# A change to a kernel

A Trainium2 kernel in Tile. Each change is traced through the code before it is run; then its result is given, and at the end why.

## The inputs

From the reference program:

~~~python
D_MODEL = 1024
BATCH = 1
SEQ = 512
DEPTH = 2
N_MIXERS = 2
EPS = 1e-6
LRU_WIDTH = 1280
LRU_BLOCKS = 10
LRU_BLOCK_W = LRU_WIDTH // LRU_BLOCKS
LRU_CONV = 4
LRU_C = 8.0
N_HEADS = 16
HEAD_DIM = 64
N_KV = 4
GROUP = N_HEADS // N_KV
N_BRANCH = 3
CMP_BLOCK = 32
CMP_STRIDE = 16
CMP_HIDDEN = 256
SEL_BLOCK = 64
N_SELECT = 8
WINDOW = 512
Q_BLOCK = 64
FORCED_BONUS = 1e4
NEG = -1e30
Q_COLS = N_HEADS * HEAD_DIM
KV_COLS = 2 * N_KV * HEAD_DIM
NSA_IN = Q_COLS + N_BRANCH * KV_COLS + N_BRANCH * N_HEADS
D_FF = 3072
FFN_CONV = 3
kernel_name = "hybrid_rglru_nsa_convffn"
_drawn_inputs = setup_inputs
def setup_inputs(seed: int = 0) -> dict:
    key = jax.random.key(seed)
    ks = iter(jax.random.split(key, 32))
    n_a = len(range(0, DEPTH, N_MIXERS))
    n_b = len(range(1, DEPTH, N_MIXERS))
    def nrm(shape, scale):
        return jax.random.normal(next(ks), shape, jnp.float32) * scale
    def gain(shape):
        return 1.0 + nrm(shape, 0.05)
    x = nrm((BATCH, SEQ, D_MODEL), 1.0)
    lru_norm_g = gain((n_a, D_MODEL))
    lru_w_in = nrm((n_a, D_MODEL, 2 * LRU_WIDTH), D_MODEL ** -0.5)
    lru_conv_w = nrm((n_a, LRU_CONV, LRU_WIDTH), LRU_CONV ** -0.5)
    lru_conv_b = nrm((n_a, LRU_WIDTH), 0.02)
    lru_gate_w = nrm((n_a, 2, LRU_BLOCKS, LRU_BLOCK_W, LRU_BLOCK_W), LRU_BLOCK_W ** -0.5)
    lru_gate_b = nrm((n_a, 2, LRU_WIDTH), 0.1)
    a_c = jax.random.uniform(next(ks), (n_a, LRU_WIDTH), jnp.float32, 0.9, 0.999)
    s = a_c ** (1.0 / LRU_C)
    lru_a_param = jnp.log(s) - jnp.log1p(-s)
    lru_w_out = nrm((n_a, LRU_WIDTH, D_MODEL), LRU_WIDTH ** -0.5)
    nsa_norm_g = gain((n_b, D_MODEL))
    nsa_w_in = nrm((n_b, D_MODEL, NSA_IN), D_MODEL ** -0.5)
    nsa_cmp_pos = nrm((n_b, 2, CMP_BLOCK, HEAD_DIM), 0.1)
    nsa_cmp_w1 = nrm((n_b, 2, CMP_BLOCK * HEAD_DIM, CMP_HIDDEN), (CMP_BLOCK * HEAD_DIM) ** -0.5)
    nsa_cmp_b1 = nrm((n_b, 2, CMP_HIDDEN), 0.02)
    nsa_cmp_w2 = nrm((n_b, 2, CMP_HIDDEN, HEAD_DIM), CMP_HIDDEN ** -0.5)
    nsa_w_out = nrm((n_b, Q_COLS, D_MODEL), Q_COLS ** -0.5)
    ffn_norm_g = gain((DEPTH, D_MODEL))
    ffn_w_in = nrm((DEPTH, D_MODEL, 2 * D_FF), D_MODEL ** -0.5)
    ffn_conv_w = nrm((DEPTH, FFN_CONV, D_FF), FFN_CONV ** -0.5)
    ffn_conv_b = nrm((DEPTH, D_FF), 0.02)
    ffn_w_out = nrm((DEPTH, D_FF, D_MODEL), D_FF ** -0.5)
    final_norm_g = gain((D_MODEL,))
    return {"x": x, "lru_norm_g": lru_norm_g, "lru_w_in": lru_w_in, "lru_conv_w": lru_conv_w,
            "lru_conv_b": lru_conv_b, "lru_gate_w": lru_gate_w, "lru_gate_b": lru_gate_b,
            "lru_a_param": lru_a_param, "lru_w_out": lru_w_out, "nsa_norm_g": nsa_norm_g,
            "nsa_w_in": nsa_w_in, "nsa_cmp_pos": nsa_cmp_pos, "nsa_cmp_w1": nsa_cmp_w1,
            "nsa_cmp_b1": nsa_cmp_b1, "nsa_cmp_w2": nsa_cmp_w2, "nsa_w_out": nsa_w_out,
            "ffn_norm_g": ffn_norm_g, "ffn_w_in": ffn_w_in, "ffn_conv_w": ffn_conv_w,
            "ffn_conv_b": ffn_conv_b, "ffn_w_out": ffn_w_out, "final_norm_g": final_norm_g}
def setup_inputs(seed=0):
    import zlib
    import numpy as np
    out = dict(_drawn_inputs(seed))
    spreads = {}
    factors = {'lru_gate_b': 3.014, 'nsa_norm_g': 2.73, 'nsa_cmp_b1': 8.0, 'ffn_conv_b': 3.863}
    for name, (base, spread) in spreads.items():
        noise = np.random.default_rng([zlib.crc32(name.encode()), seed]).standard_normal(out[name].shape)
        drawn = base * np.exp(spread * noise) if base else spread * noise
        out[name] = __import__('jax').numpy.asarray(drawn.astype(out[name].dtype))
    for name, factor in factors.items():
        out[name] = (out[name] * factor).astype(out[name].dtype)
    return out
~~~

## The kernel

This version passes the check below. Parts that the changes do not touch are left out, as marked.

~~~python
from contextlib import ExitStack
import numpy as np
import concourse.bass as bass
import concourse.bacc as bacc
import concourse.tile as tile
from concourse import mybir
from concourse.bass_utils import run_bass_kernel_spmd
F32 = mybir.dt.float32
F32R = mybir.dt.float32r
AF = mybir.ActivationFunctionType
ALU = mybir.AluOpType
AX = mybir.AxisListType
NEG = -1e30
NT = 512
KD = 8
# ... lines 16 to 22 stand in the diff
SLOPE = [2.0 ** (-0.5 * (h + 1)) for h in range(16)]
P_LRUG, P_NSAG, P_FFNG, P_FING = 0, 8, 16, 32
P_CW, P_CB, P_GB, P_AP = 40, 80, 90, 110
# ... lines 26 to 33 stand in the diff
    c[:, C_ID:C_ID + 128] = np.eye(128)
    d = np.arange(512)[None] - 384 - p
    c[:, C_D:C_D + 512] = np.where(d <= 0, d, NEG)
    for i in range(4):
        t = 128 * i + p
        j = np.arange(32)[None]
        dd = np.where((16 * j + 31 <= t) & (j < 31), 16 * j + 15.5 - t, NEG)
        c[:, C_DC + 32 * i:C_DC + 32 * i + 32] = dd
    for m in range(8):
        c[:64, C_SC + m] = 0.125 / SLOPE[2 * m]
# ... lines 44 to 49 stand in the diff
        self.ctx, self.tc, self.a, self.stages = ctx, tc, a, stages
        self.nc = tc.nc
        nc = self.nc
        self.T, self.V, self.S, self.G = nc.tensor, nc.vector, nc.scalar, nc.gpsimd
        ep = lambda **k: ctx.enter_context(tc.tile_pool(**k))
# ... lines 55 to 61 stand in the diff
            gw = lambda n: (a["lru_gate"][n], 256, True)
            for n in range(NB):
                w.append((a["lru_in"][n], 1024, True))
                w.append((a["lru_in"][NB + n], 1024, True))
                if n > 0:
                    w.append(gw(n - 1))
            oa = [(a["lru_oa"][m], 128 * KA, True) for m in range(KD)]
            ob = [(a["lru_ob"][m], 128 * (NB - KA), True) for m in range(KD)]
            w += [gw(NB - 1)] + oa[:DEF] + ob[:DEF]
            for m in range(DEF, KD):
                w += [oa[m], ob[m]]
        for l in range(2):
            if l == 1 and "nsa" in self.stages:
                w += self.nsa_plan()
            if f"ffn{l}" in self.stages:
                for f in range(NF):
                    w.append((a["ffn_in"][l, f], 1024, True))
                    w.append((a["ffn_in"][l, NF + f], 1024, True))
                for m in range(KD):
                    for c in range(3):
                        w.append((a["ffn_out"][l, m, c], 1024, True))
        self.ws, self.wi, self.wd, self.wsp = w, 0, 0, 0
        self.wraw, self.wt = {}, {}
    def _dma(self, i):
        src, n, sp = self.ws[i]
        raw = self.wp.tile([128, 1024], F32, name="wraw", bufs=2)
        self.nc.sync.dma_start(raw[:, :n], src)
        self.wraw[i] = raw
    def _split(self, i):
        src, n, sp = self.ws[i]
        raw = self.wraw.pop(i)
# ... lines 93 to 95 left out
        hi = self.wp.tile([128, 1024], F32R, name="whi", bufs=3)
        lo = self.wp.tile([128, 1024], F32R, name="wlo", bufs=3)
# ... lines 98 to 100 left out
    def w(self):
        i = self.wi
        self.wi += 1
        while self.wd < min(i + DMA, len(self.ws)):
            self._dma(self.wd)
            self.wd += 1
        while self.wsp < min(i + 1 + SPL, len(self.ws)):
            with self.tc.high_priority(offset=HP):
                self._split(self.wsp)
            self.wsp += 1
        return self.wt.pop(i)
    def mm3(self, ps, wh, wl, xh, xl, first, last):
        mm = self.T.matmul
        mm(ps, wh, xh, start=first, stop=False)
        mm(ps, wh, xl, start=False, stop=False)
        mm(ps, wl, xh, start=False, stop=last)
    def proj(self, ps, w, xs, ks, nk=KD, M=128, off=0):
        hi, lo = w
        for j, k in enumerate(ks):
            xh, xl = xs[k]
            sl = slice(j * M, (j + 1) * M)
            self.mm3(ps, hi[:, sl], lo[:, sl], xh, xl, k == 0, k == nk - 1)
    def tact(self, out, in_, func, **k):
        ins = self.S.activation(out, in_, func, **k)
        ins = getattr(ins, "ins", ins)
        grp = {AF.Tanh: AF.Sigmoid}.get(func, func)
        if grp == self.tgrp:
            deps = self.tins[:1]
        else:
            deps, self.tins, self.tgrp = self.tins, [], grp
        for d in deps:
            self.tc.add_manual_dep(ins, d, mybir.DependencyInfo(
                mybir.DependencyClass.NoSync, mybir.DependencyReason.DATA), reason="table order")
        self.tins.append(ins.name)
    def norm_begin(self, gcol):
        self.gcol = gcol
        self.ssum = self.np_.tile([128, NT], F32, name="ssum", bufs=1)
        self.xs = [None] * KD
# ... lines 139 to 142 left out
    def norm_split(self, k):
        x = self.x[k]
        g = self.prm[:, self.gcol + k:self.gcol + k + 1]
        xh = self.cp.tile([128, NT], F32R, name=f"xh{k}")
        xl = self.cp.tile([128, NT], F32R, name=f"xl{k}")
        self.S.activation(xh, x, AF.Copy, scale=g)
        self.V.scalar_tensor_tensor(xl, x, g, xh.bitcast(F32), op0=ALU.mult, op1=ALU.subtract)
        self.xs[k] = (xh, xl)
    def norm_sq(self, k):
        x = self.x[k]
        if k == 0:
            self.S.activation(self.ssum, x, AF.Square)
        else:
# ... lines 156 to 175 stand in the diff
        self.rbc = self.np_.tile([128, NT], F32, name="rbc", bufs=1)
        self.S.activation(self.rbc, ps, AF.Copy)
    def start(self):
        nc, a = self.nc, self.a
        self.prm = self.cp.tile([128, P_END], F32, name="prm")
        self.cst = self.cp.tile([128, C_END], F32, name="cst")
        self.x = [self.cp.tile([128, NT], F32, name=f"x{k}") for k in range(KD)]
        self.plan()
        self.tins, self.tgrp = [], None
        self.mhalf = self.cp.tile([128, 4], F32, name="mhalf")
        self.V.memset(self.mhalf, -0.5)
        warm = self.cp.tile([128, 4], F32, name="warm")
        self.S.activation(warm, self.mhalf, AF.Copy)
        nc.scalar.dma_start(self.prm, a["prm"])
# ... lines 190 to 194 left out
        nc.scalar.dma_start(self.cst, a["cst"])
        self.ident = self.cst[:, C_ID:C_ID + 128]
# ... lines 197 to 216 left out
                self.ffn(int(s[-1]))
        self.final()
    def resid(self, m, ps, last=True):
        self.V.tensor_add(self.x[m], ps, self.x[m])
        if last:
            if m == 0:
# ... lines 223 to 229 stand in the diff
            if raw:
                self.V.tensor_copy(o, self.x[k])
            else:
                self.V.scalar_tensor_tensor(o, self.x[k], self.prm[:, P_FING + k:P_FING + k + 1],
                                            self.rbc, op0=ALU.mult, op1=ALU.mult)
            (self.nc.scalar if k % 2 else self.nc.sync).dma_start(self.a["out"][k], o)
    def lru(self):
        S, V, G, T, prm = self.S, self.V, self.G, self.T, self.prm
# ... lines 238 to 245 stand in the diff
            def project(d, n):
                d[n] = acc.tile([128, NT], F32, name="acc")
                self.proj(d[n], self.w(), self.xs, range(KD))
            def yev(n):
                y[n] = hp.tile([128, NT], F32R, name=f"hh{n}").bitcast(F32)
                V.tensor_mul(y[n], py[n], self.rbc)
            def conv(n):
                xr = p.tile([128, NT], F32, name="xr")
                V.tensor_mul(xr, px[n], self.rbc)
                xc[n] = p.tile([128, NT], F32, name="xc", bufs=3)
                S.activation(xc[n], xr, AF.Identity, scale=col(P_CW + 30 + n), bias=col(P_CB + n))
                for k in (2, 1, 0):
                    d = 3 - k
                    V.scalar_tensor_tensor(xc[n][:, d:], xr[:, :NT - d], col(P_CW + 10 * k + n),
                                           xc[n][:, d:], op0=ALU.mult, op1=ALU.add)
                ch = p.tile([128, NT], F32R, name="ch")
                cl = p.tile([128, NT], F32R, name="cl")
                S.activation(ch, xc[n], AF.Copy)
                V.tensor_sub(cl, xc[n], ch.bitcast(F32))
                xcs[n] = (ch, cl)
            def gate_mm(n):
                hi, lo = self.w()
                pg[n] = []
                for j in range(2):
                    ps = acc.tile([128, NT], F32, name="pg", bufs=2)
                    sl = slice(128 * j, 128 * j + 128)
# ... lines 272 to 284 left out
            def sqrts(ns):
                for n in ns:
                    sq[n] = p.tile([128, NT], F32, name="sqr", bufs=5)
# ... lines 288 to 315 left out
            def burst(ns):
# ... lines 317 to 319 left out
                for j, n in enumerate(ns):
# ... lines 321 to 324 left out
            for n in range(NB):
                project(py, n)
                if n > 0:
                    conv(n - 1)
                if n > 1:
                    gate_act(n - 2)
                    if n - 2 in last:
                        burst(last[n - 2])
                tick()
                project(px, n)
# ... lines 335 to 341 stand in the diff
            def outp(ps, ks):
                hi, lo = self.w()
                for j, k in enumerate(ks):
                    sl = slice(j * 128, j * 128 + 128)
                    self.mm3(ps, hi[:, sl], lo[:, sl], *hy[k], k == 0, k == NB - 1)
            conv(NB - 1)
# ... lines 348 to 350 left out
            while late:
# ... lines 352 to 355 left out
            while late:
                tick()
            po = {}
            for m in range(DEF):
                po[m] = acc.tile([128, NT], F32, name="acc")
                outp(po[m], range(KA))
            for m in range(DEF):
                outp(po[m], range(KA, NB))
                self.resid(m, po[m])
            for m in range(DEF, KD):
                po[m] = acc.tile([128, NT], F32, name="acc")
# ... lines 367 to 369 left out
    def softplus(self, hp):
        V, S = self.V, self.S
        t = lambda nm: hp.tile([128, NB], F32, name="sp_" + nm)
        z, nz, mx, ab, ex = t("z"), t("nz"), t("mx"), t("ab"), t("ex")
        V.tensor_scalar(z, self.prm[:, P_AP:P_AP + NB], -1.0, None, op0=ALU.mult)
        V.tensor_scalar(mx, z, 0.0, None, op0=ALU.max)
        V.scalar_tensor_tensor(ab, z, -1.0, z, op0=ALU.mult, op1=ALU.max)
        self.tact(ex, ab, AF.Exp, scale=-1.0)
        d, q, q2, po = t("d"), t("q"), t("q2"), t("po")
        V.tensor_scalar(d, ex, 2.0, None, op0=ALU.add)
        V.reciprocal(d, d)
        V.tensor_mul(q, ex, d)
        V.tensor_mul(q2, q, q)
        V.tensor_scalar(po, q2, 2.0 / 17.0, 2.0 / 15.0, op0=ALU.mult, op1=ALU.add)
        for k in (13, 11, 9, 7, 5, 3, 1):
            V.tensor_mul(po, po, q2)
            V.tensor_scalar(po, po, 2.0 / k, None, op0=ALU.add)
        V.tensor_mul(po, po, q)
        V.tensor_add(po, po, mx)
        sp = hp.tile([128, 2, NB], F32, name="sp")
        V.tensor_scalar(sp[:, 0], po, 4.0, None, op0=ALU.mult)
        V.tensor_scalar(sp[:, 1], po, -8.0, None, op0=ALU.mult)
        return sp
    def ffn(self, l):
        S, V, prm = self.S, self.V, self.prm
        col = lambda c: prm[:, c:c + 1]
# ... lines 396 to 408 stand in the diff
                V.tensor_mul(ar, pa, self.rbc)
                t = p.tile([128, NT], F32, name="t")
                c = P_FW + 72 * l + f
                S.activation(t, ar, AF.Identity, scale=col(c + 48), bias=col(P_FB + 24 * l + f))
                for k in (1, 0):
                    d = 2 - k
                    V.scalar_tensor_tensor(t[:, d:], ar[:, :NT - d], col(c + 24 * k), t[:, d:],
                                           op0=ALU.mult, op1=ALU.add)
                self.tact(t, t, AF.Gelu_apprx_tanh)
                b = p.tile([128, NT], F32, name="b")
                V.tensor_mul(b, pb, self.rbc)
# ... lines 420 to 422 left out
                S.activation(hh, b, AF.Copy)
                V.tensor_sub(hl, b, hh.bitcast(F32))
                h.append((hh, hl))
            for m in range(KD):
                ps = acc.tile([128, NT], F32, name="acc")
                for c in range(3):
                    self.proj(ps, self.w(), h, range(8 * c, 8 * c + 8), nk=NF)
# ... lines 430 to 450 stand in the diff
            Kch = kp.tile([128, 4, 32], F32R, name="Kch")
# ... lines 452 to 483 stand in the diff
                self.proj(ps, self.w(), self.xs, range(KD))
                return ps
            def q_tile(m):
                ps = project()
                qn = qp.tile([128, NT], F32, name="qn", bufs=1)
                V.scalar_tensor_tensor(qn, ps, cst[:, C_SC + m:C_SC + m + 1], self.rbc,
                                       op0=ALU.mult, op1=ALU.mult)
                qa = qp.tile([128, NT], F32R, name="qa")
                qb = qp.tile([128, NT], F32R, name="qb")
                S.activation(qa[:64], qn[:64], AF.Copy)
                S.activation(qb[64:], qn[64:], AF.Copy)
                V.tensor_sub(qa[64:], qn[:64], qa[:64].bitcast(F32))
                V.tensor_sub(qb[:64], qn[64:], qb[64:].bitcast(F32))
                Q[2 * m], Q[2 * m + 1] = qa, qb
            def k_tile(br, j):
                ps = project()
                kn = qp.tile([128, NT], F32, name="qn", bufs=1)
                V.tensor_mul(kn, ps, self.rbc)
                for gg in range(2):
                    g = 2 * j + gg
                    src = kn[64 * gg:64 * gg + 64]
                    for o in (gg, 1 - gg):
                        S.activation(K2h[g][64 * o:64 * o + 64, br], src, AF.Copy)
# ... lines 507 to 512 stand in the diff
                xh, xl = self.xs[k]
                sl = slice(48 * k, 48 * k + 48)
                self.mm3(pg[:48], hi[:, sl], lo[:, sl], xh, xl, k == 0, k == 7)
# ... lines 516 to 678 stand in the diff
                oh, ol = oT[g]
                S.activation(oh[:, :, qs], Ou, AF.Copy)
                V.tensor_sub(ol[:, :, qs], Ou, oh[:, :, qs].bitcast(F32))
            def outp(hf, m):
                ps = newacc()
                hi, lo = self.w()
                for j in range(4):
                    sl = slice(128 * j, 128 * j + 128)
                    oh, ol = oT[2 * hf + j // 2]
                    self.mm3(ps, hi[:, sl], lo[:, sl], oh[:, j % 2], ol[:, j % 2], j == 0, j == 3)
                self.resid(m, ps, last=(hf == 1))
            fill = [lambda m=m: q_tile(m) for m in (2, 3)]
# ... lines 691 to 706 stand in the diff
                outp(1, m)
def body(tc, a, stages=("lru", "ffn0", "nsa", "ffn1")):
    with ExitStack() as ctx:
        Trunk(ctx, tc, a, stages).run()
def pack(inputs):
    f = {k: np.asarray(v) for k, v in inputs.items()}
    kt = lambda w, m: w.reshape(-1, 128, m, 128).transpose(2, 1, 0, 3)
    c = np.ascontiguousarray
    col = lambda v: v.reshape(-1, 128).T
    d = {}
    d["x"] = c(f["x"][0].T.reshape(8, 128, 512))
    prm = [col(f["lru_norm_g"][0]), col(f["nsa_norm_g"][0]), col(f["ffn_norm_g"][0]),
           col(f["ffn_norm_g"][1]), col(f["final_norm_g"])]
    prm += [col(f["lru_conv_w"][0, k]) for k in range(4)]
    prm += [col(f["lru_conv_b"][0])]
    prm += [col(f["lru_gate_b"][0, j]) for j in range(2)]
    prm += [col(f["lru_a_param"][0])]
    prm += [col(f["ffn_conv_w"][l, k]) for l in range(2) for k in range(3)]
    prm += [col(f["ffn_conv_b"][l]) for l in range(2)]
    prm += [col(f["nsa_cmp_b1"][0, j]) for j in range(2)]
    for kv in range(2):
        for par in range(2):
            q = f["nsa_cmp_pos"][0, kv, par::2].T
# ... lines 730 to 740 left out
    kv = 1024 + 512 * np.arange(3)
# ... lines 742 to 746 left out
    w1 = f["nsa_cmp_w1"][0].reshape(2, 4, 4, 128, 256)
    d["cmp_w1"] = c(w1.transpose(0, 1, 3, 2, 4)).reshape(2, 4, 128, 1024)
    w2 = f["nsa_cmp_w2"][0].reshape(2, 2, 128, 64)
    w2 = np.concatenate([w2, w2], 3)
# ... lines 751 to 767 left out
~~~

## The check

Each version is built for the chip and then run in the instruction-level simulator with its race detector on. The run must end, and the outputs must be finite and agree with the reference within bounds. A version can fail by a data race, a semaphore race, a deadlock, NaN or inf, wrong values, a read of memory that it has not written, or a refusal by the build. The simulator fills memory that was never written with NaN and refuses most reads of bytes that still belong to an earlier tile. Tile gives a tile its slot at its first write; tiles of one tag take their slots in the order in which the code first writes them, while other ready work may be reordered; a deadlock over slots is found when the kernel is built.

## Change 1, to the kernel above

~~~diff
--- before.py
+++ after.py
@@ -16,7 +16,8 @@
 NB = 10
 NF = 24
 SPL, DMA = 2, 4
-NP = 11
+NP = 10
+NO, NTB, LEAD, FR = 1, 3, 1, 0.55
 ORD = (3, 0, 2, 1)
 HP = 100
 KA, DEF = 8, 5
@@ -26,8 +27,8 @@
 P_FW, P_FB = 120, 264
 P_B1, P_POS = 312, 316
 P_END = 380
-C_ID, C_D, C_DC, C_SC, C_ROW, C_ONE = 0, 128, 640, 768, 776, 777
-C_END = 778
+C_ID, C_D, C_DC, C_SC, C_ROW, C_ONE, C_SL = 0, 128, 640, 768, 776, 777, 778
+C_END = 794
 def constants():
     c = np.zeros((128, C_END), np.float32)
     p = np.arange(128)[:, None]
@@ -44,6 +45,7 @@
         c[64:, C_SC + m] = 0.125 / SLOPE[2 * m + 1]
     c[:, C_ROW] = np.arange(128) >= 31
     c[:, C_ONE] = 1.0
+    c[:, C_SL:C_SL + 16] = SLOPE
     return c
 class Trunk:
     def __init__(self, ctx, tc, a, stages):
@@ -55,7 +57,6 @@
         self.cp = ep(name="cp", bufs=1)
         self.wp = ep(name="wp", bufs=3)
         self.np_ = ep(name="np", bufs=2)
-        self.misc = ep(name="misc", bufs=1, space=bass.MemoryType.PSUM)
     def plan(self):
         a, w = self.a, []
         if "lru" in self.stages:
@@ -156,20 +157,20 @@
             sq = self.np_.tile([128, NT], F32, name="sq")
             self.S.activation(sq, x, AF.Square)
             self.V.tensor_add(self.ssum, self.ssum, sq)
-    def norm_finish(self):
+    def norm_finish(self, newps):
         T, V = self.T, self.V
         for k in self.sqpend:
             self.norm_sq(k)
         self.sqpend = []
-        ps = self.misc.tile([128, NT], F32, name="mps")
+        ps = newps()
         for t in range(4):
             T.matmul(ps[:, t:t + 1], self.ssum[:, 128 * t:128 * t + 128],
                      self.cst[:, C_ONE:C_ONE + 1], start=True, stop=True)
-        v = self.np_.tile([128, 4], F32, name="nv")
+        v = self.np_.tile([128, 4], F32, name="nv", bufs=1)
         V.tensor_scalar(v, ps[:, :4], 1.0 / 1024.0, 1e-6, op0=ALU.mult, op1=ALU.add)
-        self.rtok = self.np_.tile([128, 4], F32, name="rtok")
+        self.rtok = self.np_.tile([128, 4], F32, name="rtok", bufs=1)
         self.G.tensor_tensor(self.rtok, v, self.mhalf, op=ALU.pow)
-        ps = self.misc.tile([128, NT], F32, name="mps")
+        ps = newps()
         for t in range(4):
             T.matmul(ps[:, 128 * t:128 * t + 128], self.rtok[:, t:t + 1].to_broadcast([128, 128]),
                      self.ident, start=True, stop=True)
@@ -223,7 +224,8 @@
                 self.norm_begin(self.next_g)
             self.norm_add(m, self.next_split)
     def final(self):
-        self.norm_finish()
+        with self.tc.tile_pool(name="fin_ps", bufs=2, space=bass.MemoryType.PSUM) as fp:
+            self.norm_finish(lambda: fp.tile([128, NT], F32, name="acc"))
         raw = "raw" in self.stages
         for k in range(KD):
             o = self.np_.tile([128, NT], F32, name="sq")
@@ -238,8 +240,9 @@
         with ExitStack() as s:
             hp = s.enter_context(self.tc.tile_pool(name="lru_h", bufs=1))
             p = s.enter_context(self.tc.tile_pool(name="lru_t", bufs=2))
-            acc = s.enter_context(self.tc.tile_pool(name="lru_ps", bufs=5, space=bass.MemoryType.PSUM))
+            acc = s.enter_context(self.tc.tile_pool(name="lru_ps", bufs=6, space=bass.MemoryType.PSUM))
             col = lambda c: prm[:, c:c + 1]
+            newacc = lambda: acc.tile([128, NT], F32, name="acc")
             py, px, pg = {}, {}, {}
             y, xc, xcs, r, ig, u, sq = {}, {}, {}, {}, {}, {}, {}
             hy = {}
@@ -335,7 +338,7 @@
                 if n > 0:
                     gate_mm(n - 1)
                 if n == 0:
-                    self.norm_finish()
+                    self.norm_finish(newacc)
                     self.sp = self.softplus(hp)
                 yev(n)
                 tick()
@@ -396,13 +399,13 @@
         with ExitStack() as s:
             hp = s.enter_context(self.tc.tile_pool(name=f"ffn_h{l}", bufs=1))
             p = s.enter_context(self.tc.tile_pool(name=f"ffn_t{l}", bufs=2))
-            acc = s.enter_context(self.tc.tile_pool(name=f"ffn_ps{l}", bufs=6, space=bass.MemoryType.PSUM))
+            acc = s.enter_context(self.tc.tile_pool(name=f"ffn_ps{l}", bufs=8, space=bass.MemoryType.PSUM))
             h = []
             for f in range(NF):
                 pa = acc.tile([128, NT], F32, name="acc")
                 self.proj(pa, self.w(), self.xs, range(KD))
                 if f == 0:
-                    self.norm_finish()
+                    self.norm_finish(lambda: acc.tile([128, NT], F32, name="acc"))
                 pb = acc.tile([128, NT], F32, name="acc")
                 self.proj(pb, self.w(), self.xs, range(KD))
                 ar = p.tile([128, NT], F32, name="ar")
@@ -430,21 +433,22 @@
                 self.resid(m, ps)
     def nsa_plan(self):
         a = self.a
-        w = [(a["nsa_v"][c], 1024, True) for c in range(4)]
-        w.append((a["nsa_g"], 384, True))
         i = lambda m: (a["nsa_in"][m], 1024, True)
-        w += [i(m) for m in (8, 9, 10, 11, 12, 14, 0, 1)]
-        for kv in range(2):
-            w += [(a["cmp_w1"][kv, c], 1024, False) for c in range(4)]
-        w.append((a["cmp_w2"], 512, False))
+        w = [i(m) for m in (8, 9, 10, 11)]
+        w += [(a["nsa_v"][c], 1024, True) for c in range(4)]
+        w += [(a["nsa_g"], 384, True)]
+        w += [i(m) for m in (12, 14, 0, 1)]
         w += [i(m) for m in (2, 3, 13, 15, 4, 5, 6, 7)]
         w += [(a["nsa_out"][h, m], 512, True) for h in range(2) for m in range(KD)]
         return w
     def nsa(self):
         S, V, G, T, prm, cst = self.S, self.V, self.G, self.T, self.prm, self.cst
-        tc = self.tc
+        tc, a = self.tc, self.a
         with ExitStack() as s:
             kp = s.enter_context(tc.tile_pool(name="nsa_k", bufs=1))
+            qp = s.enter_context(tc.tile_pool(name="nsa_q", bufs=3))
+            accp = s.enter_context(tc.tile_pool(name="nsa_acc", bufs=2, space=bass.MemoryType.PSUM))
+            newacc = lambda: accp.tile([128, NT], F32, name="acc")
             K2h = [kp.tile([128, 2, NT], F32R, name=f"K2h{g}") for g in range(4)]
             K2l = [kp.tile([128, 2, NT], F32R, name=f"K2l{g}") for g in range(4)]
             V2 = kp.tile([128, 4, 2, 4, 128], F32R, name="V2")
@@ -452,32 +456,6 @@
             Kcl = kp.tile([128, 4, 32], F32R, name="Kcl")
             Vc = kp.tile([128, 4, 128], F32R, name="Vc")
             gtok = kp.tile([128, 4, 48], F32, name="gtok")
-            with tc.tile_pool(name="nsa_vps", bufs=1, space=bass.MemoryType.PSUM) as vps:
-                pv = [vps.tile([128, NT], F32, name=f"v{t}") for t in range(4)]
-                for c in range(4):
-                    hi, lo = self.w()
-                    for kk in range(2):
-                        k = 2 * c + kk
-                        xh, xl = self.xs[k]
-                        sl = slice(512 * kk, 512 * kk + 512)
-                        for t in range(4):
-                            ts = slice(128 * t, 128 * t + 128)
-                            T.matmul(pv[t], xh[:, ts], hi[:, sl], start=(k == 0), stop=False)
-                            T.matmul(pv[t], xh[:, ts], lo[:, sl], start=False, stop=False)
-                            T.matmul(pv[t], xl[:, ts], hi[:, sl], start=False, stop=(k == 7))
-                self.norm_finish()
-                for t in range(4):
-                    rt = self.rtok[:, t:t + 1]
-                    pvv = pv[t].rearrange("p (b g d) -> p b g d", b=2, g=4)
-                    hi = V2[:, t, :, :, 0:64]
-                    S.activation(hi, pvv, AF.Copy, scale=rt)
-                    V.scalar_tensor_tensor(V2[:, t, :, :, 64:128], pvv, rt, hi.bitcast(F32),
-                                           op0=ALU.mult, op1=ALU.subtract)
-            ps_ = s.enter_context(tc.tile_pool(name="nsa_ps", bufs=2, space=bass.MemoryType.PSUM))
-            qp = s.enter_context(tc.tile_pool(name="nsa_q", bufs=3))
-            newacc = lambda: ps_.tile([128, NT], F32, name="acc", bufs=2)
-            newT = lambda: ps_.tile([128, NT], F32, name="pT", bufs=2)
-            newS = lambda: ps_.tile([128, NT], F32, name="pS", bufs=2)
             Q = {}
             def project():
                 ps = newacc()
@@ -507,6 +485,48 @@
                     for o in (0, 1):
                         V.tensor_sub(K2l[g][64 * o:64 * o + 64, br], src,
                                      K2h[g][64 * gg:64 * gg + 64, br].bitcast(F32))
+            cs = s.enter_context(ExitStack())
+            cp = cs.enter_context(tc.tile_pool(name="nsa_c", bufs=1))
+            vps = cs.enter_context(tc.tile_pool(name="nsa_vps", bufs=1, space=bass.MemoryType.PSUM))
+            Gt = [cp.tile([128, 16, 4, 31], F32, name=f"G{kv}") for kv in range(2)]
+            for kv in range(2):
+                for j in range(2):
+                    ps = project()
+                    if kv == 0 and j == 0:
+                        self.norm_finish(newacc)
+                    t0 = cp.tile([128, NT], F32, name="t0", bufs=2)
+                    V.tensor_mul(t0, ps, self.rbc)
+                    tv = t0.rearrange("p (c l) -> p l c", l=16)
+                    for gg in range(2):
+                        b = 64 * gg
+                        for par in range(2):
+                            ob = 64 * par
+                            for hf in range(2):
+                                src = tv[b:b + 64, par::2, hf:hf + 31]
+                                pc = P_POS + 32 * kv + 16 * par + 8 * hf
+                                pos = prm[b:b + 64, pc:pc + 8].unsqueeze(2).to_broadcast([64, 8, 31])
+                                eng = V if hf == 0 else G
+                                eng.tensor_add(Gt[kv][ob:ob + 64, 8 * hf:8 * hf + 8, 2 * j + gg, :],
+                                               src, pos)
+            pv = [vps.tile([128, NT], F32, name=f"v{t}") for t in range(4)]
+            for c in range(4):
+                hi, lo = self.w()
+                for kk in range(2):
+                    k = 2 * c + kk
+                    xh, xl = self.xs[k]
+                    sl = slice(512 * kk, 512 * kk + 512)
+                    for t in range(4):
+                        ts = slice(128 * t, 128 * t + 128)
+                        T.matmul(pv[t], xh[:, ts], hi[:, sl], start=(k == 0), stop=False)
+                        T.matmul(pv[t], xh[:, ts], lo[:, sl], start=False, stop=False)
+                        T.matmul(pv[t], xl[:, ts], hi[:, sl], start=False, stop=(k == 7))
+            for t in range(4):
+                rt = self.rtok[:, t:t + 1]
+                pvv = pv[t].rearrange("p (b g d) -> p b g d", b=2, g=4)
+                hi = V2[:, t, :, :, 0:64]
+                S.activation(hi, pvv, AF.Copy, scale=rt)
+                V.scalar_tensor_tensor(V2[:, t, :, :, 64:128], pvv, rt, hi.bitcast(F32),
+                                       op0=ALU.mult, op1=ALU.subtract)
             hi, lo = self.w()
             pg = newacc()
             for k in range(KD):
@@ -516,163 +536,159 @@
             gT = qp.tile([128, NT], F32, name="qn", bufs=1)
             V.tensor_mul(gT[:48], pg[:48], self.rbc[:48])
             self.tact(gT[:48], gT[:48], AF.Sigmoid)
-            pt = newT()
+            pt = newacc()
             for t in range(4):
                 T.transpose(pt[:, 48 * t:48 * t + 48], gT[:48, 128 * t:128 * t + 128], self.ident[:48, :48])
             V.tensor_copy(gtok, pt[:, :192].rearrange("p (t c) -> p t c", t=4))
             V.tensor_scalar(gtok[:, 0, 0:16], gtok[:, 0, 0:16], cst[:, C_ROW:C_ROW + 1], None, op0=ALU.mult)
-            with tc.tile_pool(name="nsa_c", bufs=1) as cp:
-                Gt = [cp.tile([128, 16, 4, 31], F32, name=f"G{kv}") for kv in range(2)]
-                for kv in range(2):
-                    for j in range(2):
-                        ps = project()
-                        t0 = cp.tile([128, NT], F32, name="t0", bufs=2)
-                        V.tensor_mul(t0, ps, self.rbc)
-                        tv = t0.rearrange("p (c l) -> p l c", l=16)
-                        for gg in range(2):
-                            b = 64 * gg
-                            for par in range(2):
-                                ob = 64 * par
-                                for hf in range(2):
-                                    src = tv[b:b + 64, par::2, hf:hf + 31]
-                                    pc = P_POS + 32 * kv + 16 * par + 8 * hf
-                                    pos = prm[b:b + 64, pc:pc + 8].unsqueeze(2).to_broadcast([64, 8, 31])
-                                    eng = V if hf == 0 else G
-                                    eng.tensor_add(Gt[kv][ob:ob + 64, 8 * hf:8 * hf + 8, 2 * j + gg, :],
-                                                   src, pos)
-                for br in range(2):
-                    k_tile(br, 0)
-                q_tile(0)
-                q_tile(1)
-                hid = []
-                for kv in range(2):
-                    pm = [newacc() for _ in range(2)]
-                    for c in range(4):
-                        raw = self.w()
-                        for jj in range(4):
-                            j = 4 * c + jj
-                            for m in range(2):
-                                T.matmul(pm[m][:, :124], raw[:, 256 * jj + 128 * m:256 * jj + 128 * m + 128],
-                                         Gt[kv][:, j].rearrange("p g c -> p (g c)"),
-                                         start=(j == 0), stop=(j == 15))
-                    hd = cp.tile([128, 2, 4, 32], F32, name=f"hid{kv}")
-                    V.memset(hd[:, :, :, 31:32], 0.0)
-                    for m in range(2):
-                        S.activation(hd[:, m, :, :31], pm[m][:, :124].rearrange("p (g c) -> p g c", g=4),
-                                     AF.Gelu_apprx_tanh, bias=prm[:, P_B1 + 2 * kv + m:P_B1 + 2 * kv + m + 1])
-                    hid.append(hd)
-                w2 = self.w()
-                pk = newacc()
+            for br in range(2):
+                k_tile(br, 0)
+            hid = []
+            w1 = []
+            for kv in range(2):
+                pm = [newacc() for _ in range(2)]
+                for c in range(4):
+                    raw = cp.tile([128, 1024], F32, name="w1", bufs=3)
+                    self.nc.sync.dma_start(raw, a["cmp_w1"][kv, c])
+                    for jj in range(4):
+                        j = 4 * c + jj
+                        for m in range(2):
+                            T.matmul(pm[m][:, :124], raw[:, 256 * jj + 128 * m:256 * jj + 128 * m + 128],
+                                     Gt[kv][:, j].rearrange("p g c -> p (g c)"),
+                                     start=(j == 0), stop=(j == 15))
+                hd = cp.tile([128, 2, 4, 32], F32, name=f"hid{kv}")
+                V.memset(hd[:, :, :, 31:32], 0.0)
                 for m in range(2):
-                    T.matmul(pk[:, :128], w2[:, 128 * m:128 * m + 128],
-                             hid[0][:, m].rearrange("p g c -> p (g c)"), start=(m == 0), stop=(m == 1))
-                Kcf = Kch.rearrange("p g c -> p (g c)")
-                S.activation(Kcf, pk[:, :128], AF.Copy)
-                V.tensor_sub(Kcl.rearrange("p g c -> p (g c)"), pk[:, :128], Kcf.bitcast(F32))
-                hv4 = cp.tile([128, 2, 4, 4, 32], F32, name="hv4")
+                    self.tact(hd[:, m, :, :31], pm[m][:, :124].rearrange("p (g c) -> p g c", g=4),
+                              AF.Gelu_apprx_tanh, bias=prm[:, P_B1 + 2 * kv + m:P_B1 + 2 * kv + m + 1])
+                hid.append(hd)
+            w2 = cp.tile([128, 512], F32, name="w2")
+            self.nc.sync.dma_start(w2, a["cmp_w2"])
+            pk = newacc()
+            for m in range(2):
+                T.matmul(pk[:, :128], w2[:, 128 * m:128 * m + 128],
+                         hid[0][:, m].rearrange("p g c -> p (g c)"), start=(m == 0), stop=(m == 1))
+            Kcf = Kch.rearrange("p g c -> p (g c)")
+            S.activation(Kcf, pk[:, :128], AF.Copy)
+            V.tensor_sub(Kcl.rearrange("p g c -> p (g c)"), pk[:, :128], Kcf.bitcast(F32))
+            hv4 = cp.tile([128, 2, 4, 4, 32], F32, name="hv4")
+            for m in range(2):
+                V.tensor_copy(hv4[:, m], hid[1][:, m].unsqueeze(2).to_broadcast([128, 4, 4, 32]))
+            pk = newacc()
+            for g in range(4):
                 for m in range(2):
-                    V.tensor_copy(hv4[:, m], hid[1][:, m].unsqueeze(2).to_broadcast([128, 4, 4, 32]))
-                pk = newacc()
-                for g in range(4):
-                    for m in range(2):
-                        T.matmul(pk[:, 64 * g:64 * g + 64], hv4[:, m, g].rearrange("p r c -> p (r c)"),
-                                 w2[:, 256 + 128 * m:256 + 128 * m + 64], start=(m == 0), stop=(m == 1))
-                pkv = pk[:, :256].rearrange("p (g d) -> p g d", g=4)
-                S.activation(Vc[:, :, :64], pkv, AF.Copy)
-                V.tensor_sub(Vc[:, :, 64:], pkv, Vc[:, :, :64].bitcast(F32))
+                    T.matmul(pk[:, 64 * g:64 * g + 64], hv4[:, m, g].rearrange("p r c -> p (r c)"),
+                             w2[:, 256 + 128 * m:256 + 128 * m + 64], start=(m == 0), stop=(m == 1))
+            pkv = pk[:, :256].rearrange("p (g d) -> p g d", g=4)
+            S.activation(Vc[:, :, :64], pkv, AF.Copy)
+            V.tensor_sub(Vc[:, :, 64:], pkv, Vc[:, :, :64].bitcast(F32))
+            q_tile(0)
+            q_tile(1)
+            cs.close()
             ap_ = s.enter_context(tc.tile_pool(name="nsa_a", bufs=2))
-            Pbd = []
-            for b in range(1):
-                pair = []
-                for nm in ("h", "l"):
-                    t = ap_.tile([128, 4, 128], F32R, name=f"pbd{nm}{b}", bufs=1)
-                    G.memset(t.bitcast(F32), 0.0)
-                    pair.append(t)
-                Pbd.append(pair)
+            ps_ = s.enter_context(tc.tile_pool(name="nsa_ps", bufs=1, space=bass.MemoryType.PSUM))
+            newT = lambda: ps_.tile([128, NT], F32, name="pT", bufs=NTB)
+            newS = lambda: ps_.tile([128, NT], F32, name="pS", bufs=2)
+            newP = lambda dt: ap_.tile([128, NT], dt, name="P", bufs=NP)
             oT = {}
-            def scores(g, i):
+            Vz = ap_.tile([128, 4, 128], F32R, name="Vz", bufs=1)
+            G.memset(Vz.bitcast(F32), 0.0)
+            def compressed(g):
+                pc = newT()
+                for i in range(4):
+                    for r in range(4):
+                        lq = Q[4 * g + r][:, 128 * i:128 * i + 128]
+                        co = pc[:, 128 * i + 32 * r:128 * i + 32 * r + 32]
+                        T.matmul(co, lq, Kch[:, g], start=True, stop=False)
+                        T.matmul(co, lq, Kcl[:, g], start=False, stop=True)
+                X = ap_.tile([128, NT], F32, name="X", bufs=1)
+                v4 = lambda t: t.rearrange("p (i r c) -> p i r c", i=4, r=4)
+                v3 = lambda t: t.rearrange("p (h c) -> p h c", c=32)
+                dt = cst[:, C_DC:C_DC + 128].rearrange("p (i c) -> p i c", c=32)
+                V.tensor_add(v4(X), v4(pc), dt.unsqueeze(2).to_broadcast([128, 4, 4, 32]))
+                mx = ap_.tile([128, 16], F32, name="mx", bufs=1)
+                V.reduce_max(mx, v3(X), axis=AX.X)
+                V.tensor_sub(v3(X), v3(X), mx.unsqueeze(2).to_broadcast([128, 16, 32]))
+                for i in range(4):
+                    sl = cst[:, C_SL + 4 * g:C_SL + 4 * g + 4].unsqueeze(2).to_broadcast([128, 4, 32])
+                    G.tensor_mul(v4(X)[:, i], v4(X)[:, i], sl)
+                self.tact(X, X, AF.Exp)
+                sm = ap_.tile([128, 4, 4], F32, name="smc", bufs=1)
+                V.reduce_sum(sm.rearrange("p i r -> p (i r)"), v3(X), axis=AX.X)
+                V.reciprocal(sm, sm)
+                V.tensor_mul(sm, sm, gtok[:, :, 4 * g:4 * g + 4])
+                G.tensor_mul(v3(X), v3(X), sm.rearrange("p i r -> p (i r)").unsqueeze(2).to_broadcast([128, 16, 32]))
+                pt = newT()
+                for i in range(4):
+                    ts = slice(128 * i, 128 * i + 128)
+                    T.transpose(pt[:, ts], X[:, ts], self.ident)
+                ph = ap_.tile([128, NT], F32R, name="ch", bufs=1)
+                pl = ap_.tile([128, NT], F32R, name="cl", bufs=1)
+                S.activation(ph, pt, AF.Copy)
+                V.tensor_sub(pl, pt, ph.bitcast(F32))
+                return ph, pl
+            def scores(g, i, br):
                 n = 128 * (i + 1)
-                sm = ap_.tile([128, 3, 4], F32, name="sm")
-                nm = ap_.tile([128, 3, 4], F32, name="nm")
-                P = {}
+                sm = ap_.tile([128, 4], F32, name="sm")
+                nm = ap_.tile([128, 4], F32, name="nm")
+                P = []
                 qs = slice(128 * i, 128 * i + 128)
+                per = 4 // (i + 1)
                 for r in range(4):
                     h = 4 * g + r
                     lq = Q[h][:, qs]
-                    sl = SLOPE[h]
-                    sp = None
-                    for br in range(2):
-                        if i >= 2 or br == 0:
-                            sp = newS()
-                        o = 256 * br if i < 2 else 0
-                        so = sp[:, o:o + n]
-                        T.matmul(so, lq, K2h[g][:, br, :n], start=True, stop=False)
-                        T.matmul(so, lq, K2l[g][:, br, :n], start=False, stop=True)
-                        if i >= 2 or br == 0:
-                            pt = ap_.tile([128, NT], F32, name="P", bufs=NP)
-                        pp = pt[:, o:o + n]
-                        V.tensor_tensor_reduce(pp, so, cst[:, C_D + 384 - 128 * i:C_D + 512],
-                                               -sl, 3e38, ALU.add, ALU.min,
-                                               accum_out=nm[:, br + 1, r:r + 1])
-                        self.tact(pp, pp, AF.Exp, scale=-1.0, bias=nm[:, br + 1, r:r + 1],
-                                  accum_out=sm[:, br + 1, r:r + 1])
-                        P[r, br] = pp
-                pc = newS()
-                Pc = ap_.tile([128, 4, 32], F32, name="Pc")
+                    if r % per == 0:
+                        sp, pt = newS(), newP(F32)
+                    o = n * (r % per)
+                    so, pp = sp[:, o:o + n], pt[:, o:o + n]
+                    T.matmul(so, lq, K2h[g][:, br, :n], start=True, stop=False)
+                    T.matmul(so, lq, K2l[g][:, br, :n], start=False, stop=True)
+                    V.tensor_tensor_reduce(pp, so, cst[:, C_D + 384 - 128 * i:C_D + 512],
+                                           -SLOPE[h], 3e38, ALU.add, ALU.min,
+                                           accum_out=nm[:, r:r + 1])
+                    self.tact(pp, pp, AF.Exp, scale=-1.0, bias=nm[:, r:r + 1],
+                              accum_out=sm[:, r:r + 1])
+                    P.append(pp)
+                c = ap_.tile([128, 4], F32, name="c")
+                V.reciprocal(c, sm)
+                gc = 16 * (br + 1) + 4 * g
+                V.tensor_mul(c, c, gtok[:, i, gc:gc + 4])
                 for r in range(4):
-                    lq = Q[4 * g + r][:, qs]
-                    co = pc[:, 32 * r:32 * r + 32]
-                    T.matmul(co, lq, Kch[:, g], start=True, stop=False)
-                    T.matmul(co, lq, Kcl[:, g], start=False, stop=True)
-                for r in range(4):
-                    V.tensor_tensor_reduce(Pc[:, r], pc[:, 32 * r:32 * r + 32],
-                                           cst[:, C_DC + 32 * i:C_DC + 32 * i + 32],
-                                           -SLOPE[4 * g + r], 3e38, ALU.add, ALU.min,
-                                           accum_out=nm[:, 0, r:r + 1])
-                    self.tact(Pc[:, r], Pc[:, r], AF.Exp, scale=-1.0, bias=nm[:, 0, r:r + 1],
-                              accum_out=sm[:, 0, r:r + 1])
-                c = ap_.tile([128, 3, 4], F32, name="c")
-                V.reciprocal(c, sm)
-                V.tensor_mul(c, c, gtok[:, i].rearrange("p (b g r) -> p b g r", b=3, g=4)[:, :, g])
-                for br in range(2):
+                    G.tensor_scalar(P[r], P[r], c[:, r:r + 1], 1.0, op0=ALU.mult, op1=ALU.mult)
+                return P
+            def values(g, i, br, P):
+                qs = slice(128 * i, 128 * i + 128)
+                if br == 0:
+                    self.po = ps_.tile([128, NT], F32, name="pO", bufs=NO)
+                    if i == ORD[0]:
+                        for r in range(4):
+                            q = slice(32 * r, 32 * r + 32)
+                            V.tensor_copy(Vz[q, r], Vc[q, g].bitcast(F32))
+                po = self.po
+                for kt in range(i + 1):
+                    pt = newT()
                     for r in range(4):
-                        G.tensor_scalar(P[r, br], P[r, br], c[:, br + 1, r:r + 1], 1.0,
-                                        op0=ALU.mult, op1=ALU.mult)
-                V.tensor_mul(Pc, Pc, c[:, 0].unsqueeze(2).to_broadcast([128, 4, 32]))
-                return P, Pc
-            def values(g, i, P, Pc):
-                qs = slice(128 * i, 128 * i + 128)
-                po = ps_.tile([128, NT], F32, name="pO", bufs=1)
-                first = True
-                for br in range(2):
-                    for kt in range(i + 1):
-                        pt = newT()
+                        T.transpose(pt[:, 128 * r:128 * r + 128], P[r][:, 128 * kt:128 * kt + 128], self.ident)
+                    ph = self.np_.tile([128, NT], F32R, name="sq")
+                    pl = ap_.tile([128, NT], F32R, name="pl")
+                    S.activation(ph, pt, AF.Copy)
+                    V.tensor_sub(pl, pt, ph.bitcast(F32))
+                    T.matmul(po, V2[:, kt, br, g], ph, start=(br == 0 and kt == 0), stop=False)
+                    if br == 1 and kt == i:
                         for r in range(4):
-                            T.transpose(pt[:, 128 * r:128 * r + 128], P[r, br][:, 128 * kt:128 * kt + 128],
-                                        self.ident)
-                        ph = self.np_.tile([128, NT], F32R, name="sq")
-                        pl = ap_.tile([128, NT], F32R, name="pl")
-                        S.activation(ph, pt, AF.Copy)
-                        V.tensor_sub(pl, pt, ph.bitcast(F32))
-                        T.matmul(po, V2[:, kt, br, g], ph, start=first, stop=False)
-                        T.matmul(po, V2[:, kt, br, g], pl, start=False, stop=False)
-                        first = False
-                pt = newT()
-                T.transpose(pt[:, :128], Pc.rearrange("p r c -> p (r c)"), self.ident)
-                bh, bl = Pbd[0]
-                for r in range(4):
-                    q = slice(32 * r, 32 * r + 32)
-                    S.activation(bh[q, r], pt[q, :128], AF.Copy)
-                    V.tensor_sub(bl[q, r], pt[q, :128], bh[q, r].bitcast(F32))
-                T.matmul(po, Vc[:, g], bh.rearrange("p r q -> p (r q)"), start=False, stop=False)
-                T.matmul(po, Vc[:, g], bl.rearrange("p r q -> p (r q)"), start=False, stop=True)
+                            for pc in Pc[g]:
+                                T.matmul(po[:, 128 * r:128 * r + 128], Vz[:, r], pc[:, qs],
+                                         start=False, stop=False)
+                    T.matmul(po, V2[:, kt, br, g], pl, start=False, stop=(br == 1 and kt == i))
+                if br == 0:
+                    return
                 tmp = self.np_.tile([128, 4, 128], F32, name="ssum", bufs=1)
                 pov = po.rearrange("p (r q) -> p r q", r=4)
                 S.activation(tmp[:64], pov[64:], AF.Copy)
                 Ou = ap_.tile([128, 2, 128], F32, name="Ou", bufs=1)
                 for e in range(2):
                     V.tensor_add(Ou[64 * e:64 * e + 64], pov[:64, e::2], tmp[:64, e::2])
-                if i == ORD[0]:
+                if g not in oT:
                     pl_, hn, ln = (ap_, f"oh{g}", f"ol{g}") if g < 2 else (kp, f"K2h{g - 2}", f"K2l{g - 2}")
                     oT[g] = (pl_.tile([128, 2, NT], F32R, name=hn, bufs=1),
                              pl_.tile([128, 2, NT], F32R, name=ln, bufs=1))
@@ -691,16 +707,19 @@
             fill += [lambda br=br: k_tile(br, 1) for br in range(2)]
             fill += [lambda m=m: q_tile(m) for m in (4, 5, 6, 7)]
             fill += [lambda m=m: outp(0, m) for m in range(KD)]
-            units = [(g, i) for g in range(4) for i in ORD]
-            pend = None
-            for j, (g, i) in enumerate(units):
-                cur = (g, i, *scores(g, i))
-                if pend:
-                    values(*pend)
-                    if j > 0 and fill:
+            units = [(g, i, br) for g in range(4) for i in ORD for br in range(2)]
+            Pc, Ps = {}, []
+            nf = len(fill)
+            for j in range(len(units) + LEAD):
+                if j < len(units):
+                    g, i, br = units[j]
+                    Ps.append(scores(*units[j]))
+                    if i == ORD[0] and br == 1:
+                        Pc[g] = compressed(g)
+                if j >= LEAD:
+                    values(*units[j - LEAD], Ps[j - LEAD])
+                    while fill and (nf - len(fill)) < (j - LEAD + 1) * FR:
                         fill.pop(0)()
-                pend = cur
-            values(*pend)
             while fill:
                 fill.pop(0)()
             for m in range(KD):
~~~

### Trace

1. The diff, hunk by hunk.
 - Constants: `NP` 11 to 10; `NO, NTB, LEAD, FR = 1, 3, 1, 0.55`; `C_SL` at 778, `C_END` 794, filled with `SLOPE`.
 - `misc` PSUM pool removed; `norm_finish(newps)` takes its two tiles from the caller; `nv`, `rtok` get one buffer.
 - `final`: own PSUM pool of 2. `lru_ps`: 5 to 6. `ffn_ps`: 6 to 8.
 - `nsa_plan`: new order, `cmp_w1`/`cmp_w2` dropped from it.
 - `nsa`: `nsa_acc` (2 banks), compressed K/V projections first, then `v0..v3`, gates, `k_tile`, direct DMAs `w1`/`w2`, then `q_tile(0)`, `q_tile(1)`, `cs.close()`.
 - Attention: `compressed(g)` with tags `X`, `mx`, `smc`, `ch`, `cl`; `Vz`; `scores` and `values` per (g, i, br); `oT` created on first use.
 - Main loop: 32 units, fills paced by `FR`.

2. PSUM banks. LRU: `acc` 6 plus `pg` 2 is 8. FFN: 8. NSA first part: `acc` 2 plus `v0..v3` 4 is 6. After `cs.close()`: `acc` 2, `pT` 3, `pS` 2, `pO` 1, again 8. `final` opens 2 after the others closed. Each fits the 8 banks stated in the Trainium skill's "PSUM — Partial Sum Buffer".

3. Do the NSA norm tiles deadlock on two `acc` slots? `ps = project()` holds one until `V.tensor_mul(t0, ps, self.rbc)`, which needs `rbc`. The first `newps()` takes the other, and its last reader is the `V.tensor_scalar(v, ps[:, :4], ...)`. That slot then returns to the free pool and the second `newps()` can take it. No wait goes back to the held tile, since slots are drawn from whichever is free.

4. Weight order. Calls to `self.w()` are: four projects (8, 9, 10, 11), four `nsa_v`, `nsa_g`, `k_tile(0,0)` and `k_tile(1,0)` (12, 14), `q_tile(0)`, `q_tile(1)` (0, 1). The fills take 2, 3, 13, 15, 4, 5, 6, 7, then `nsa_out`. This equals the plan entry by entry. The `w1` and `w2` tiles are written by their own DMAs before their matmuls.

5. `compressed(g)`. Does column order hold? `co` is `128*i + 32*r`, `v4` views it as (i r c), and `dt` is broadcast over r. One tensor input is in PSUM, the other in SBUF. GpSimd touches only `X` and `cst`, both SBUF. `C_SL + 4g` to `+4` ends at 794, inside `C_END`. A fully masked row gives X - mx = 0, exp 1, sum 32, and `gtok` is zeroed there by `C_ROW`. Finite. Column 31 of `Kch` comes from the memset in `hd`, so it is written.

6. `Vz`: zeroed once, then for each g the four diagonal blocks are copied at (g, 3, br 0). Every g overwrites the same blocks, off-diagonal stays zero. The transpose of `X` puts (r c) on partitions, so `Vz[:, r]` against `pc[:, qs]` selects head r. `po` is started full width at br 0, kt 0, so the 128-column matmuls with `start=False` add onto set bits. Same value as before.

7. Slot lifetimes. P tiles per unit: i=3 four, i=0 one (per=4), i=2 four (4//3=1), i=1 two. With `LEAD` 1, two neighbouring units hold at most 8 of 10. `ch`/`cl` for g are written at j = 8g+1; the last reader of g-1 is unit 8g-1, coded at j = 8g. In order. `pO` is a single slot used by br 0 then br 1 of one (g, i), with no other `pO` between. `pT` is short-lived with 3.

8. SBUF for `nsa_a`: P loses 2 KiB, the two Pbd tiles (4 KiB) and Pc (1 KiB) go; X, Vz, ch, cl add 8 KiB. Net growth is about 1 KiB before the small tiles, against savings in `nsa_c` placement. No total can be formed from the printed lines, and growth is small.

9. Fill pacing: are Q and K ready in time? At j the loop has issued values for n = j units and ceil(0.55 n) fills. Before scores of g=1 (j=8), n=7: 3.85, so 4 fills: `q_tile(2)`, `q_tile(3)`, both `k_tile(br,1)`. Before g=2 (j=16), n=15: at least the eight q/k fills. Producers are ahead of those readers.

10. Is `outp(0, m)` late enough? The fill list has 2 + 2 + 4 = 8 entries before it, so index 8 is `outp(0, 0)`. It reads `oh[:, j % 2]` and `ol[:, j % 2]` of `oT[0]` and `oT[1]`, all 512 columns. Trips by hand:
 - j=1, n=1: 0 < 0.55, one fill.
 - j=14, n=14: limit 7.7, eight fills in total.
 - j=15, n=15: limit 8.25, and 8 < 8.25 holds, so a ninth fill is popped: `outp(0, 0)`.
 The units of g=1 are 8 to 15, in order i = 3, 0, 2, 1 with br 0 and 1 each. At j=15 `values` runs on unit 14, which is (1, 1, 0), and it ends at `if br == 0: return`. Unit 15, (1, 1, 1), is the one that writes `oT[1][...][:, :, 128:256]`, and it is coded at j=16.

11. Could anything have written those columns earlier? `oT[1]` is made at unit 9, (1, 3, 1), with columns 384:512; unit 11 writes 0:128, unit 13 writes 256:384. Columns 128:256 of `oh1` and `ol1` have no writer before `outp(0, 0)`, and there is no memset on them. Dependencies follow code order, so the later write is ordered after this read rather than before it. The old loop had 16 units and one fill per unit from j=1: its ninth fill came at j=9, after units 0 to 8, with group 1 ending at unit 7. Splitting by branch removed that margin by one unit.

12. What the read meets: `oh1` and `ol1` lie in `nsa_a`, opened after `nsa_c` and `nsa_vps` closed, so the bytes are most likely those of earlier tiles, otherwise never written. Either is an uninitialised read of a tile part. It precedes any NaN or wrong value in the output, and does not depend on the schedule.

13. Forecast: banks, weight order, `Vz` algebra and slot lifetimes all hold; the ninth fill runs one unit early on every schedule and should be stopped as a read of unwritten or foreign bytes in `oT[1]`. NaN in the residual is the lesser alternative.

Verdict before the run: it reads memory that it has not written, or goes out of bounds (chance of passing: 4 in 100).

### Result

The version read memory that it had not written, or went out of bounds.

~~~text
RuntimeError: Attempt to read data for sbuf tensor oh1_6084 (id: 947) accessed memory that's potentially conflicting with
  - b_3571 (line 421, 
~~~

## Trying a fix

Steps 10 to 12 found it. The message, cut after `(line 421, `, refuses a read of `oh1_6084` over bytes of `b_3571`: `outp(0, 0)` at j=15 precedes unit 15. A repair must move the ninth fill past j=16; `FR` alone sets that, keeping branch-split pacing.

~~~diff
--- before.py
+++ after.py
@@ -18,5 +18,5 @@
 SPL, DMA = 2, 4
 NP = 10
-NO, NTB, LEAD, FR = 1, 3, 1, 0.55
+NO, NTB, LEAD, FR = 1, 3, 1, 0.5
 ORD = (3, 0, 2, 1)
 HP = 100
~~~

With 0.5 the limit is 8.0 at j=16, so `8 < 8.0` stops the ninth fill until j=17, after unit 15. Four fills still precede j=8 and eight precede j=16; all sixteen are issued by j=31. Pool sizes and weight order stay. Moved fills could upset the three `qa` and `qb` slots, but reader groups keep their order. A numeric or race fault hidden behind the refused read is the larger risk. Chance of passing: 87 in 100.

The patched version passed the check.

The run confirms that the delayed fill cures the fault and that the fit and slots still build; it was not run on a chip. "must move the ninth fill past j=16" is too strong: at j=16 it would follow `values` of unit 15. The patch pops it one trip later than needed and spreads sixteen fills to j=31 instead of j=28. It holds only while 15 × `FR` is at most 8; nothing ties `outp` to its last writer.

## Why change 1 failed

The check refuses most reads of bytes that still belong to an earlier tile, this one among them. Of the writes to its tile, Tile makes a read wait only for those that are coded before it. Earlier, one `values` call finished both branches of a unit, and one fill followed each call, so group 1 was complete before `outp`.

A chip would be harmed too, though not run: leftover data, not attention output, would enter `self.x` through `resid`.

The trace in hindsight. The forecast was right. Step 10 decided it: its limits of 7.7 and 8.25 and the early return of unit 14 recount correctly, and step 11 finds no other writer of columns 128:256.

Step 11's last sentence blames the split alone. The old loop issued one fill per whole unit, which is 0.5 per branch unit, and the patched version keeps the split and has the ninth fill after unit 16. The split together with a rate of 0.55 put it before unit 15.

Step 5 is wrong that GpSimd touches only `X` and `cst`: the second `G.tensor_mul` in `compressed` also reads `sm`. That tile is in SBUF too, so its conclusion stands.

Step 8 is false in "savings in `nsa_c` placement": that pool gains three `w1` buffers of 4 KiB and a `w2` of 2 KiB, 14 KiB in all. The step also rested on a total it could not form; the failing version reached the simulator and the patched version passed, so the fit and the absence of a slot deadlock (step 3) are settled. Step 12's guess, bytes "most likely those of earlier tiles", is confirmed by the message.

To carry over. When a loop is split into finer units and side work is paced by a fraction, find the first consumer in the side list, compute the trip that pops it, and check that the unit doing its last write is coded earlier, counting units that return before they write.
